# A change to a kernel

A Trainium2 kernel in raw Bass. Each change is traced through the code before it is run; then its result is given, and at the end why.

## The inputs

From the reference program:

~~~python
D_MODEL = 1024
BATCH = 1
SEQ = 512
DEPTH = 1
HEAD_DIM = 64
NSA_HEADS = 8
NSA_KV_HEADS = 2
SWA_HEADS = 8
SWA_KV_HEADS = 2
N_HEADS = NSA_HEADS + SWA_HEADS
MIX_WIDTH = N_HEADS * HEAD_DIM
CMP_LEN = 32
CMP_STRIDE = 16
CMP_HIDDEN = 128
SEL_LEN = 64
N_SEL = 16
NSA_WINDOW = 512
NSA_Q_BLOCK = 64
SWA_WINDOW = 128
SWA_Q_BLOCK = 128
D_FF = 2816
CONV_W = 3
PLE_DIM = 256
RMS_EPS = 1e-6
NEG_INF = -1e30
FORCE_BONUS = 1e6
NSA_Q_W = NSA_HEADS * HEAD_DIM
NSA_KV_W = NSA_KV_HEADS * HEAD_DIM
NSA_GATE_W = 3 * NSA_HEADS
SWA_Q_W = SWA_HEADS * HEAD_DIM
SWA_KV_W = SWA_KV_HEADS * HEAD_DIM
IN_SPLITS = [NSA_Q_W] + [NSA_KV_W] * 6 + [NSA_GATE_W, SWA_Q_W, SWA_KV_W, SWA_KV_W]
IN_WIDTH = sum(IN_SPLITS)
IN_SPLIT_POINTS = [int(v) for v in np.cumsum(IN_SPLITS)[:-1]]
DEPTH_2 = 2
CTX_LEN = 256
GRID_W = 64
N_MIXERS = 2
N_LAYERS_A = (DEPTH_2 + 1) // 2
N_LAYERS_B = DEPTH_2 // 2
BRANCH_WIDTH = D_MODEL
DA_HEAD_DIM = 64
DA_HEADS = BRANCH_WIDTH // (2 * DA_HEAD_DIM)
def setup_inputs(seed=0):
    out = dict(first_inputs(seed))
    for name, value in second_inputs(seed + 1).items():
        if name != "x":
            out[name + "_2"] = value
    return out
def setup_inputs(seed=0):
    import zlib
    import numpy as np
    out = dict(_drawn_inputs(seed))
    spreads = {}
    factors = {'cmp_pe_k': 8.0,
     'cmp_pe_v': 5.615,
     'attn_post_g': 3.562,
     'mlp_pre_g': 3.393,
     'conv_b': 8.0,
     'mlp_post_g': 5.152,
     'ada_b_2': 4.837,
     'pre_g_2': 3.731,
     'post_g_2': 4.706,
     'a_lambda_2': 3.996,
     'a_subln_g_2': 6.148,
     'b_qk_g_2': 8.0}
    for name, (base, spread) in spreads.items():
        noise = np.random.default_rng([zlib.crc32(name.encode()), seed]).standard_normal(out[name].shape)
        drawn = base * np.exp(spread * noise) if base else spread * noise
        out[name] = __import__('jax').numpy.asarray(drawn.astype(out[name].dtype))
    for name, factor in factors.items():
        out[name] = (out[name] * factor).astype(out[name].dtype)
    return out
~~~

## The kernel

This version passes the check below. Parts that the changes do not touch are left out, as marked.

~~~python
import math
import numpy as np
import concourse.bass as bass
from concourse import mybir
F32 = mybir.dt.float32
F32R = mybir.dt.float32r
I32 = mybir.dt.int32
ALU = mybir.AluOpType
ACT = mybir.ActivationFunctionType
AX = mybir.AxisListType
P = 128
S = 512
C = 256
D = 1024
KD = D // P
TX, TC = S // P, C // P
TA = TX + TC
T6 = TA * P
HD = 64
GD = 128
# ... lines 21 to 23 left out
PE_IN = 256
KP = PE_IN // P
# ... lines 26 to 29 left out
EPS = 1e-6
BIG = 1e30
LAM_INIT = 0.8 - 0.6 * math.exp(-0.3 * 0)
# ... lines 33 to 35 left out
Q_SCALES = [-(HD ** -0.5) / SLOPES[8 + i] for i in range(8)] + [-(HD ** -0.5) / SLOPES[i] for i in range(8)]
# ... lines 37 to 46 stand in the diff
        self.h, self.name, self.n, self.known, self.seen = nc.alloc_semaphore(name), name, 0, known, {}
    def up(self, event=None, by=1):
        self.n += by
        if event is not None:
            self.seen[event] = self.n
        return self.h, by
    def at(self, event):
        if self.known is None:
            return self.h, 1
        return self.h, self.known[self.name][event]
    def now(self):
        assert self.n > 0, self.name
        return self.h, self.n
# ... lines 60 to 82 left out
        self.nc, self.offset = nc, offset
    def tile(self, name, shape, dtype=F32):
        t = self.nc.alloc_sbuf_tensor_at(name, shape, dtype, offset=self.offset)
        self.offset += -(-4 * math.prod(shape[1:]) // 32) * 32
        return t
class Kernel:
    def __init__(self, nc, ins, outs, known):
        self.nc, self.ins, self.outs = nc, ins, outs
        self.sig = {n: Signal(nc, n, known) for n in SIGNALS}
        self.x_dram = nc.dram_tensor("x_scratch", [P, TX, D], F32).ap()
        self.gate_dram = nc.dram_tensor("gate_scratch", [3, D], F32).ap()
# ... lines 94 to 103 left out
    def lay_memory(self):
        nc = self.nc
        self.ps = nc.alloc_psum_tensor("ps", [P, 8, 512], F32)
# ... lines 107 to 109 left out
        self.ident, self.newton, self.small = m.tile("ident", [P, P]), m.tile("newton", [P, 8]), m.tile("small", [P, 8])
        self.ones, self.gsub = self.small[:, 0:1], self.small[:, 1:3]
        self.gx, self.cvec = m.tile("gx", [P, 4, KD]), m.tile("cvec", [P, 2, KD])
        self.halves, self.stat = m.tile("halves", [P, 2, 20]), m.tile("stat", [P, 2, 20])
        self.squares_y = m.tile("squares_y", [P, TX, 2])
        self.csil, self.adab = m.tile("csil", [P, 2, KD]), m.tile("adab", [P, 2, 3 * KD])
        self.postg, self.mod = m.tile("post_gains", [P, 2, KD]), m.tile("mod", [P, 4, 3 * KD])
# ... lines 117 to 120 left out
        self.acc, self.piece = m.tile("mod_acc", [P, 2, 512]), m.tile("mod_piece", [P, 3, 512])
# ... lines 122 to 163 left out
        self.y4 = m.tile("y4", [P, TX, D])
        self.post4 = m.tile("post4", [P, D])
        assert m.offset <= base + 32768
        m = Memory(nc, after_h)
        self.h6 = m.tile("h6_hi", [P, KD, T6], F32R), m.tile("h6_lo", [P, KD, T6], F32R)
        after_h6 = m.offset
        self.prow, self.pcol = m.tile("p_rows", [P, TX, PE_IN]), m.tile("p_cols", [P, KP, S])
# ... lines 171 to 176 stand in the diff
        self.v6, self.z6 = m.tile("v6", [P, 2, TA, P]), m.tile("z6", [P, T6])
        self.rot, self.rot2 = m.tile("rot6", [P, 4, 2, HD]), m.tile("rot6b", [P, 4, HD])
        assert m.offset <= after_h
# ... lines 180 to 188 left out
        m = Memory(nc, base + 8 * D)
        self.junkk, self.ssk = m.tile("junk_k", [P, GD]), m.tile("ssk", [P, 2, 12])
        m = Memory(nc, after_h - 32768)
        self.first_kv8 = m.tile("w_kv8_hi", [P, KD, 512], F32R), m.tile("w_kv8_lo", [P, KD, 512], F32R)
# ... lines 193 to 198 stand in the diff
        self.x7, self.post7 = m.tile("x7", [P, TA, D]), m.tile("post7", [P, 2, D])
        late = Memory(nc, m.offset)
        self.y7, self.tmp7 = m.tile("y7", [P, 2, D]), m.tile("tmp7", [P, 2, 512])
# ... lines 202 to 214 left out
    def x4(self, t):
        return self.x4a[:, t, :] if t < TX - 1 else self.x4b[:, :]
# ... lines 217 to 221 left out
        ins, w = self.ins, []
# ... lines 223 to 227 left out
        for nh in range(2):
# ... lines 229 to 232 left out
        for nh in range(2):
# ... lines 234 to 237 left out
        for nh in range(2):
            w.append((("gate", nh), [(0, 512, ins["w_ple_gate"][:, nh * 512:(nh + 1) * 512])], 0, KD))
        for hd in range(8):
            w.append((("head", hd), [(P * j, P, a_in[:, hd * P + j * D:hd * P + j * D + P]) for j in range(4)], 0, KD))
        for nh in range(2):
# ... lines 243 to 248 left out
        for nh in range(2):
# ... lines 250 to 263 left out
    def accs(self, layer, j):
        return self.acc1[:, j, :, :] if (layer, j) < (0, EARLY_MOD) else self.acc
    def xin(self):
        return self.ins["x"].rearrange("(t p) d -> p t d", p=P)
    def ctx_in(self):
# ... lines 269 to 274 stand in the diff
    def chunks(self, b, row4=4):
# ... lines 276 to 324 left out
def pool_program(k, pool):
# ... lines 326 to 330 left out
        pool.tensor_scalar(k.rows1[:, t, :], k.rows1[:, t, :], k.stat[:, 1, t:t + 1], None, ALU.mult).then_inc(*s["scaled"].up(("x1", t)))
    pair = 0
    for i, (tile, pieces, row0, chunks) in enumerate(k.weights):
# ... lines 334 to 336 left out
        for q in range(0, chunks, 2):
# ... lines 338 to 341 left out
            if q == 0:
                if tile == ("ff", 0):
                    pool.wait_ge(*s["o_lo"].at(6 * TX - 1))
                elif tile == ("kv8",):
                    pool.wait_ge(*s["y_lo"].at(7))
                elif k.before_in_slot[tile] is not None:
# ... lines 348 to 353 stand in the diff
                    pool.wait_ge(*s["roped8"].at(("kv8", TX + 1)))
            pool.tensor_scalar(hi, raw, 1.0, 0.0, ALU.mult, ALU.add).then_inc(*s["pool_step"].up())
            pool.wait_ge(*s["pool_step"].now())
            pool.tensor_tensor(lo, raw, hi, ALU.subtract).then_inc(*s["w_split"].up(pair))
# ... lines 358 to 367 left out
def pe_cols(k, pe, cols, tile, chunks, bank, c0, event, n=S):
# ... lines 369 to 373 left out
def pe_rows(k, pe, cols, tile, chunks, t, bank, c0, n, event, out0=0, start=True, stop=True, k0=0):
    for c in range(chunks):
        if c % 2 == 0:
            pe.wait_ge(*split_at(k, tile, c))
        a = [x[:, k0 + c, t * P:(t + 1) * P] for x in cols]
        m = three(pe, k.ps[:, bank, out0:out0 + n], a, k.hl(tile, c, c0, n), start and c == 0, stop and c == chunks - 1)
    m.then_inc(*k.sig["prod"].up(event))
def pe_turn(k, pe, row, bank, g, event):
    for j in range(4):
        c = (4 * g + j) * P
        m = pe.transpose(k.ps[:, bank, j * P:(j + 1) * P], row[:, c:c + P], k.ident[:, :])
    m.then_inc(*k.sig["turn_ps"].up(event))
# ... lines 386 to 415 left out
    return next(q for q in qs if slot in q.slots)
# ... lines 417 to 428 left out
    for hd in range(8):
        units += beside_units(hd)
    return units
def head_bank(k, unit):
    kind, hd, t = unit
    return EARLY[t] if kind == "row" and hd == 0 and t in EARLY else 5 + k.bank_order.index(unit) % 2
def head_read(unit):
    kind, hd, t = unit
# ... lines 437 to 628 left out
def pe_mod_sum(k, pe, layer, j, bank, c0=0):
# ... lines 630 to 632 left out
    for stream in range(2):
# ... lines 634 to 640 left out
    for stream in range(2):
# ... lines 642 to 650 left out
    def turn_out(t):
        pe.wait_ge(*s["scaled"].at(("out1", t)))
        if t == 0:
            pe.wait_ge(*s["o_lo"].at(6 * TX - 1))
        for g in range(2):
            if t > 0:
                pe.wait_ge(*s["turn_lo"].at(("h2", t - 1, g)))
            pe_turn(k, pe, k.rows1[:, t, :], 6 + g, g, ("h2", t, g))
# ... lines 659 to 664 left out
        for nh in range(2):
# ... lines 666 to 685 left out
def pe_gate_up(k, pe):
# ... lines 687 to 691 left out
    for j in range(1, N_FT):
        for i in range(4):
# ... lines 694 to 698 left out
            if i == 3 and j % 2 == 0:
                pe_mod_sum(k, pe, *GATE_UP_MOD[j // 2 - 1], bank)
                pe.wait_ge(*s["mod"].at(GATE_UP_MOD[j // 2 - 1]))
            pe_cols(k, pe, k.h1, ("ff", j), KD, bank, (i % 2) * FT + (i // 2) * P, ("ff", j, i))
def pe_down(k, pe):
    s = k.sig
    pe.wait_ge(*s["ff_lo"].at((N_FT - 1, 1)))
    pe_mod_end(k, pe, 0, 4)
    for nh in range(2):
        k0 = 0
        for i, c in enumerate(DOWN_PARTS):
# ... lines 710 to 794 stand in the diff
    m.then_inc(*s["head_turned"].up((hd, t)))
# ... lines 796 to 799 left out
        bank, i = head_bank(k, unit), k.bank_order.index(unit)
# ... lines 801 to 805 left out
        tile = ("head", h)
# ... lines 807 to 843 left out
def pe_head_at(k, pe, hd, i, j):
    s = k.sig
    if j == 0:
        pe.wait_ge(*s["head_mixed"].at((hd, i)))
# ... lines 848 to 854 stand in the diff
    m.then_inc(*s["head_at_ps"].up((hd, i, j)))
    k.at_before = (hd, i, j)
def pe_head_values(k, pe, hd, pair):
# ... lines 858 to 864 left out
        m = pe.matmul(out, k.v6[:, hd % 2, c, :], k.at6[:, c, :], start=c == chunks[0], stop=c == TA - 1)
# ... lines 866 to 886 stand in the diff
        for n in range(12):
# ... lines 888 to 901 left out
        for _ in beside:
# ... lines 903 to 907 left out
def pe_out0(k, pe):
    s = k.sig
    def turn_out(t):
        pe.wait_ge(*s["scaled"].at(("out3", t)))
        for g in range(2):
            if t > 0:
                pe.wait_ge(*s["turn_tmp"].at(("h8", t - 1, g)))
            pe_turn(k, pe, k.rows6[:, t % 2, :], 6 + g, g, ("h8", t, g))
# ... lines 916 to 919 left out
        for nh in range(2):
# ... lines 921 to 944 left out
    s, bank = k.sig, bank8(unit)
# ... lines 946 to 1028 left out
        half = len(chunks) // 2
# ... lines 1030 to 1046 left out
    for nh in range(2):
# ... lines 1048 to 1056 left out
        for nh in range(2):
# ... lines 1058 to 1061 left out
        for nh in range(2):
            part(t, nh, range(KD))
def act_turn(k, act, hi, bank, event, gain=None):
    s = k.sig
    act.wait_ge(*s["turn_ps"].at(event))
    if gain is None:
        act.activation(hi, k.chunks(bank), ACT.Copy, scale=1.0).then_inc(*s["turn_hi"].up(event))
        return
    for j in range(4):
        m = act.activation(hi[:, j, :], k.ps[:, bank, j * P:(j + 1) * P], ACT.Copy, scale=gain[:, j:j + 1])
    m.then_inc(*s["turn_hi"].up(event))
# ... lines 1073 to 1083 left out
def act_squares(k, act, x, junk, i, event):
    act.activation(junk[:, :], x, ACT.Square, accum_out=k.halves[:, 0, i:i + 1]).then_inc(*k.sig["sq"].up(event))
def act_scale(k, act, out, x, i, event):
    act.activation(out, x, ACT.Copy, scale=k.stat[:, 1, i:i + 1]).then_inc(*k.sig["scaled"].up(event))
# ... lines 1088 to 1098 left out
    s, ins = k.sig, k.ins
# ... lines 1100 to 1134 left out
    for _ in early[0]:
# ... lines 1136 to 1147 left out
    for _ in range(2):
# ... lines 1149 to 1155 left out
    for _ in early[1]:
# ... lines 1157 to 1203 left out
        before = quad_of(qs, slot - SLOTS_P)
# ... lines 1205 to 1274 left out
    def turn_out(t):
        for g in range(2):
            act_turn(k, act, k.h1[0][:, 4 * g:4 * g + 4, t * P:(t + 1) * P], 6 + g, ("h2", t, g), gain=k.gx[:, 1, 4 * g:4 * g + 4])
# ... lines 1278 to 1289 left out
    before = rows is not None and t > 0
# ... lines 1291 to 1306 left out
def act_gate_up(k, act):
# ... lines 1308 to 1313 left out
    mod = None
    for j in range(N_FT):
        if j % 2 == 0 and j < N_FT - 1:
            mod = act_mod_loads(k, act, *GATE_UP_MOD[j // 2], 2)
        for e in range(2):
# ... lines 1319 to 1327 left out
            act.activation(a_ps, a_ps, ACT.Tanh, scale=GELU_C).then_inc(*s["ff_th"].up((j, e)))
            act.wait_ge(*s["ff_gated"].at((j, e)))
            act.copy(k.g[0][:, f, :], u_ps).then_inc(*s["ff_hi"].up((j, e)))
            for _ in range(0 if j == N_FT - 1 else ((1, 3), (3, 2))[j % 2][e]):
                next(mod)
def act_mod_end(k, act, layer):
    s = k.sig
    for stream in range(2):
        n = 2 * layer + stream
# ... lines 1337 to 1343 stand in the diff
    act.wait_ge(*s["prod"].at(("ff", N_FT - 1, 3)))
    act.dma_start(k.post4[:, :], k.row(k.ins["mlp_post_g"])).then_inc(*s["post4_in"].up("all", 16))
    for t in range(TX - 1):
        act.dma_start(k.x4(t), k.x_dram[:, t, :]).then_inc(*s[f"x4_in{t}"].up("x", 16))
# ... lines 1348 to 1428 stand in the diff
        act.wait_ge(*s["head_valued"].at((hd - 2, 2)))
    act.copy(k.v6[:, hd % 2, t, :], k.ps[:, bank, 256:384]).then_inc(*s["head_v"].up((hd, t)))
def act_head_turned(k, act, hd, t):
    s, b, cols = k.sig, hd % 2, slice(t * P, (t + 1) * P)
    turned = k.ps[:, 7, :].rearrange("p (v n) -> p v n", v=4)
    act.wait_ge(*s["head_turned"].at((hd, t)))
    act.activation(k.q6[0:HD, b, :, cols], turned[0:HD, 0:2, :], ACT.Copy, scale=-(HD ** -0.5))
    act.activation(k.k6[:, b, :, cols], turned[:, 2:4, :], ACT.Copy, scale=1.0).then_inc(*s["head_hi"].up((hd, t)))
# ... lines 1437 to 1440 left out
        bank = head_bank(k, unit)
# ... lines 1442 to 1462 left out
    act.activation(x, k.outs6(), ACT.Ln, scale=1.0 / P, bias=k.lamt[:, 4:5]).then_inc(*s["head_ln"].up(hd))
    act.wait_ge(*s["head_ln"].at(hd))
    act.activation(x, x, ACT.Exp, scale=-0.5).then_inc(*s["head_rstd"].up(hd))
# ... lines 1466 to 1486 left out
def act_head_at(k, act, hd, i, j):
# ... lines 1488 to 1493 left out
    act.copy(k.at6[:, chunks[0]:chunks[-1] + 1, (t % 2) * P:(t % 2 + 1) * P],
# ... lines 1495 to 1512 stand in the diff
            for _ in range(n):
                next(beside, None)
# ... lines 1515 to 1538 left out
        for _ in beside:
# ... lines 1540 to 1556 left out
    def turn_out(t):
        gain, shift = k.modulated(1, t)
        for g in range(2):
            ks = slice(4 * g, 4 * g + 4)
            act_turn_shifted(k, act, k.h6[0][:, ks, t * P:(t + 1) * P], k.tmp7[:, g, :], 6 + g, ("h8", t, g),
                             ("h8", t - 1, g) if t > 0 else None, gain[:, ks], shift[:, ks])
# ... lines 1563 to 1585 left out
    s, bank = k.sig, bank8(("kv8", t))
# ... lines 1587 to 1602 left out
    s, bank = k.sig, bank8(unit)
    act.wait_ge(*s["prod"].at(unit))
    if unit[0] == "row8":
        _, pair, t = unit
# ... lines 1607 to 1699 left out
def dve_rsqrt(k, dve, out, ssq, count, event):
    for _ in dve_rsqrt_steps(k, dve, out, ssq, count, event):
        pass
def dve_inverse_rms(k, dve, i0, i1, event):
    dve_rsqrt(k, dve, k.stat[:, 1, i0:i1], k.halves[:, 0, i0:i1], D, event)
def dve_turn(k, dve, hi, lo, bank, event, gain=None):
    s = k.sig
    dve.wait_ge(*s["turn_hi"].at(event))
    if gain is None:
        dve.tensor_tensor(lo, k.chunks(bank), hi, ALU.subtract).then_inc(*s["turn_lo"].up(event))
        return
    for j in range(4):
        m = dve.scalar_tensor_tensor(lo[:, j, :], k.ps[:, bank, j * P:(j + 1) * P], gain[:, j:j + 1], hi[:, j, :], ALU.mult, ALU.subtract)
    m.then_inc(*s["turn_lo"].up(event))
def dve_turn_shifted(k, dve, hi, lo, tmp, event):
    s = k.sig
    dve.wait_ge(*s["turn_hi"].at(event))
    dve.tensor_tensor(lo, tmp.rearrange("p (k n) -> p k n", k=4), hi, ALU.subtract).then_inc(*s["turn_lo"].up(event))
# ... lines 1718 to 1743 left out
    for _ in dve_mod_steps(k, dve, 0, 0, 3):
# ... lines 1745 to 1770 left out
    for _ in dve_mod_steps(k, dve, 0, 1, 3):
# ... lines 1772 to 1825 left out
    gate = k.gates[:, :, g * 12:(g + 1) * 12].rearrange("p t (e b) -> p t e b", b=3)[:, :, :, 0]
# ... lines 1827 to 1885 left out
def dve_mod_steps(k, dve, layer, j, slots):
    s = k.sig
    yield
    for c in range(KD):
# ... lines 1890 to 1899 left out
        for stream in range(2):
            acc, w, piece = k.accs(layer, j)[:, stream, :], k.csil[:, stream, c:c + 1], k.pieces(layer, j)[:, i, :]
# ... lines 1902 to 1909 left out
def dve_mod_sum(k, dve, layer, j, bank, c0=0):
    s = k.sig
    dve.wait_ge(*s["acc_ps"].at((layer, j)))
    dve.tensor_tensor(k.mod[:, 2 * layer:2 * layer + 2, j * 4:j * 4 + 4], k.ps[:, bank, c0:c0 + 8].rearrange("p (s c) -> p s c", s=2),
                      k.adab[:, layer:layer + 1, j * 4:j * 4 + 4].to_broadcast([P, 2, 4]), ALU.add).then_inc(*s["mod"].up((layer, j)))
def dve_mod_end(k, dve, layer, bank):
    s = k.sig
    for stream in range(2):
        n = 2 * layer + stream
        m = k.mod[:, n, :]
        dve.wait_ge(*s["mod"].at((layer, 5)))
        dve.scalar_tensor_tensor(m[:, KD:2 * KD], m[:, KD:2 * KD], 1.0, k.gx[:, 2 + layer, :], ALU.add, ALU.mult)
        dve.tensor_tensor(m[:, 2 * KD:3 * KD], m[:, 2 * KD:3 * KD], k.postg[:, layer, :], ALU.mult).then_inc(*s["mod_end"].up(n))
# ... lines 1923 to 1929 stand in the diff
    dve_inverse_rms(k, dve, 2 * t, 2 * t + (2 if before else 1), (tag, t))
    dve.wait_ge(*s["rms"].at((tag, t)))
    for name, event in loads:
# ... lines 1933 to 1936 left out
    m.then_inc(*s["dve_step"].up())
# ... lines 1938 to 1942 left out
def dve_project_out(k, dve):
    s = k.sig
    def turn_out(t):
        for g in range(2):
            ks = slice(4 * g, 4 * g + 4)
            dve_turn(k, dve, *(x[:, ks, t * P:(t + 1) * P] for x in k.h1), 6 + g, ("h2", t, g), gain=k.gx[:, 1, ks])
# ... lines 1949 to 1955 left out
def dve_gate_up(k, dve):
    s = k.sig
    dve.wait_ge(*s["conv_in"].at("all"))
    mod = None
    for j in range(N_FT):
        if j % 2 == 0 and j < N_FT - 1:
            mod = dve_mod_steps(k, dve, *GATE_UP_MOD[j // 2], 2)
        if j % 2 == 0 and j > 0:
            dve_mod_sum(k, dve, *GATE_UP_MOD[j // 2 - 1], ff_bank(j, 3))
        for e in range(2):
# ... lines 1966 to 1968 left out
            dve.scalar_tensor_tensor(ce[:, 1:S], a_ps[:, 0:S - 1], k.conv[:, 1, f:f + 1], ce[:, 1:S], ALU.mult, ALU.add).then_inc(*s["dve_step"].up())
# ... lines 1970 to 1979 left out
            dve.tensor_tensor(k.g[1][:, f, :], u_ps, k.g[0][:, f, :], ALU.subtract).then_inc(*s["ff_lo"].up((j, e)))
            for _ in range(0 if j == N_FT - 1 else ((1, 3), (3, 2))[j % 2][e]):
                next(mod)
def dve_down(k, dve):
    s = k.sig
    dve_mod_end(k, dve, 0, 4)
    for b in DOWN_MOD.values():
# ... lines 1987 to 2044 stand in the diff
    shape = [P, n, half]
    a = sin.rearrange("p (o n) -> p o n", o=1)
    if s["dve_step"].n > 0:
        dve.wait_ge(*s["dve_step"].now())
# ... lines 2049 to 2051 left out
    dve.tensor_tensor(t2[:, :, half:2 * half], x[:, :, 0:half], a[:, :, half:2 * half].to_broadcast(shape), ALU.mult).then_inc(*s["dve_step"].up())
    dve.wait_ge(*s["dve_step"].now())
    if len(out.shape) == 3:
        return dve.tensor_tensor(out, t1, t2, ALU.add)
    dve.tensor_tensor(out[:, :, 1, :], t1, t2, ALU.add).then_inc(*s["dve_step"].up())
    dve.wait_ge(*s["dve_step"].now())
    return dve.tensor_tensor(out[:, :, 0, :], t1, t2, ALU.add)
def dve_head_rows(k, dve, hd, t):
    s = k.sig
# ... lines 2061 to 2069 stand in the diff
    turned = k.ps[:, 7, :].rearrange("p (v n) -> p v n", v=4)
    dve.wait_ge(*s["head_hi"].at((hd, t)))
    dve.scalar_tensor_tensor(k.q6[HD:P, b, :, cols], turned[HD:P, 0:2, :], -(HD ** -0.5), k.q6[0:HD, b, :, cols], ALU.mult, ALU.subtract)
    dve.tensor_tensor(k.k6lo[:, b, :, cols], turned[:, 2:4, :], k.k6[:, b, :, cols], ALU.subtract).then_inc(*s["head_ready"].up((hd, t)))
# ... lines 2074 to 2077 left out
        bank = head_bank(k, unit)
# ... lines 2079 to 2114 left out
def dve_head_y(k, dve, hd):
# ... lines 2116 to 2118 left out
    out = k.y6[:, hd, :] if hd < 7 else k.z6[:, :]
# ... lines 2120 to 2140 stand in the diff
            for _ in range(n):
                next(beside, None)
# ... lines 2143 to 2157 left out
        for _ in beside:
# ... lines 2159 to 2164 left out
def dve_out0(k, dve):
    s = k.sig
    def turn_out(t):
        for g in range(2):
            ks = slice(4 * g, 4 * g + 4)
            dve_turn_shifted(k, dve, *(x[:, ks, t * P:(t + 1) * P] for x in k.h6), k.tmp7[:, g, :], ("h8", t, g))
# ... lines 2171 to 2206 left out
    s, step, bank = k.sig, k.sig["dve_step"], bank8(unit)
# ... lines 2208 to 2212 left out
    _, pair, t = unit
    half = GD // 2
# ... lines 2215 to 2232 left out
    dve.tensor_reduce(f[:, 0:1], bank_view(k, [0, 1], P, 384), AX.XY, ALU.max).then_inc(*s["dve_step"].up())
# ... lines 2234 to 2256 left out
    half = GD // 2
# ... lines 2258 to 2278 left out
    for _ in dve_roots8(k, dve, 0):
# ... lines 2280 to 2316 left out
    for name, hd in (("a", HD), ("b", GD)):
# ... lines 2318 to 2348 left out
    ins = {n: nc.dram_tensor("in_" + n, a.shape, mybir.dt.from_np(a.dtype), kind="ExternalInput").ap()
           for n, a in arrays.items()}
    outs = {"out": nc.dram_tensor("out_0", (S, D), F32, kind="ExternalOutput").ap()}
# ... lines 2352 to 2358 left out
    for _ in range(2):
# ... lines 2360 to 2363 left out
~~~

## The check

Each version is built for the chip and then run in the instruction-level simulator with its race detector on. The run must end, and the outputs must be finite and agree with the reference within bounds. A version can fail by a data race, a semaphore race, a deadlock, NaN or inf, wrong values, a read of memory that it has not written, or a refusal by the build. The simulator fills memory that was never written with NaN and refuses most reads of bytes that still belong to an earlier tile.

## Change 1, to the kernel above

~~~diff
--- before.py
+++ after.py
@@ -37,10 +37,12 @@
 SLOTS_P = 8
 EARLY_MOD = 2
 GATE_UP_MOD = ((0, 2), (0, 3), (0, 4), (0, 5), (1, 0))
-DOWN_MOD = {6: (1, 1), 12: (1, 2), 18: (1, 3), 24: (1, 4), 30: (1, 5)}
+DOWN_MOD = {8: (1, 1), 14: (1, 2), 22: (1, 3), 28: (1, 4)}
+GATE_MOD = (1, 5)
+GATE_MOD_CHUNKS = (1, 1, 1, 2, 2, 1, 0, 0)
 CMP_AT = 3 * CMP_W
 CMP_PAD = 7 * CMP_W
-DOWN_PARTS = (8, 6, 4, 4)
+DOWN_PARTS = (4, 4, 6, 8)
 Y0 = TA + 2
 class Signal:
     def __init__(self, nc, name, known):
@@ -171,6 +173,9 @@
         self.wple, self.th = m.tile("w_ple", [P, KP, D]), m.tile("gate_tanh", [P, 2, 512])
         self.ctx5, self.junk5 = m.tile("ctx5", [P, TC, D]), m.tile("junk5", [P, D])
         self.x4b, self.tmp5 = m.tile("x4b", [P, D]), m.tile("tmp5", [P, 2, 512])
+        self.lam_in, self.lam_junk = m.tile("lam_in", [P, 4 * HD]), m.tile("lam_junk", [P, 2, HD])
+        self.end_col = m.tile("end_col", [P, P])
+        after_gate = m.offset
         m = Memory(nc, base)
         self.rows6 = Memory(nc, base).tile("rows6", [P, 2, D])
         self.y6, self.p6 = m.tile("y6", [P, 7, T6]), m.tile("p6", [P, 3, T6])
@@ -193,6 +198,7 @@
         m = Memory(nc, after_h6)
         self.q6, self.k6 = m.tile("q6", [P, 2, 2, T6], F32R), m.tile("k6_hi", [P, 2, 2, T6], F32R)
         self.k6lo, self.at6 = m.tile("k6_lo", [P, 2, 2, T6], F32R), m.tile("p6_turned", [P, TA, 256])
+        assert m.offset >= after_gate
         self.cosa, self.sina, self.lamt = m.tile("cos_a", [P, TX, HD // 2]), m.tile("sin_a", [P, TX, HD]), m.tile("lam", [P, 8])
         self.st6 = m.tile("st6", [P, 4, 8])
         m = Memory(nc, after_h6)
@@ -269,6 +275,8 @@
         return self.ins["ctx_2"].rearrange("(t p) d -> p t d", p=P)
     def row(self, v):
         return v.rearrange("(a n) -> a n", a=1).partition_broadcast(P)
+    def end_place(self, n):
+        return self.acc[0:KD, n, 0:P] if n < 2 else self.end_col[0:KD, :]
     def modulated(self, layer, t):
         m = self.mod[:, 2 * layer + (t >= TX), :]
         return m[:, KD:2 * KD], m[:, 0:KD]
@@ -348,6 +356,10 @@
                     pool.wait_ge(*s["prod"].at(product_behind(k.before_in_slot[tile])))
                 if tile == ("ff", 1):
                     pool.wait_ge(*s["rms"].at(("y1", "x", TX - 1)))
+                if tile == ("gate", 1):
+                    pool.wait_ge(*s["y_added"].at(TX - 1))
+                if tile == ("head", 1):
+                    pool.wait_ge(*s["rms"].at(("x4", TX - 1)))
                 if tile == ("q8", 0):
                     pool.wait_ge(*s["rms"].at(("y3", "x", TA - 1)))
                 if tile == ("z8", 0):
@@ -710,85 +722,105 @@
             for t in range(TX):
                 if nh == 1 and i == 0:
                     pe.wait_ge(*s["y_half"].at((0, t)))
+                if nh == 1 and i == 3 and t == TX - 1:
+                    pe.wait_ge(*s["mod"].at((1, 4)))
+                    pe_gate_turn_in(k, pe, 0)
                 pe_rows(k, pe, k.g, ("down", nh, i), c, t, t, 0, 512, ("down", nh, i, t), start=k0 == 0, stop=k0 + c == KF, k0=k0)
                 b = DOWN_MOD.get((4 * nh + i) * TX + t)
                 if b is not None:
                     pe.wait_ge(*(s["mod"].at((1, b[1] - 1)) if b != (1, 1) else s["end_copied"].at(1)))
                     pe_mod_sum(k, pe, *b, 4)
             k0 += c
+GATE_UNITS = [(t, nh) for nh in range(2) for t in range(TX)]
+def gate_before(u, back=2):
+    return GATE_UNITS[u - back] if u >= back else None
+def pe_gate_turn_in(k, pe, t):
+    s = k.sig
+    pe.wait_ge(*s["y_added"].at(t))
+    for g in range(2):
+        if t > 0:
+            pe.wait_ge(*s["turn_lo"].at(("in2", t - 1, g)))
+        pe_turn(k, pe, k.x4(t), 4 + g, g, ("in2", t, g))
+def out_turn_bank(t, g):
+    return 6 if g == 0 else 7 if t >= TX else 5
+def pe_gate_turn_out(k, pe, t):
+    s = k.sig
+    row = k.y4[:, t, :] if t < TX else k.ctx5[:, t - TX, :]
+    pe.wait_ge(*s["scaled"].at(("h6", t)))
+    for g in range(2):
+        if t == TX:
+            pe.wait_ge(*s["pcol"].at(g))
+        elif t == 0 and g == 1:
+            pe.wait_ge(*s["turn_lo"].at(("in2", TX - 1, 1)))
+        else:
+            pe.wait_ge(*s["turn_tmp"].at(("h6", {TX + 1: TX, 0: TX + 1}.get(t, t - 1), g)))
+        pe_turn(k, pe, row, out_turn_bank(t, g), g, ("h6", t, g))
 def pe_gate(k, pe):
     s = k.sig
-    def turn_in(t):
-        pe.wait_ge(*s["y_added"].at(t))
-        for g in range(2):
-            if t == 0:
-                pe.wait_ge(*s["mod"].at((1, 5)))
+    for u, (t, nh) in enumerate(GATE_UNITS):
+        if u + 1 < TX:
+            pe_gate_turn_in(k, pe, u + 1)
+        pe.wait_ge(*s["turn_lo"].at(("in2", t, 1)))
+        before = gate_before(u)
+        pe.wait_ge(*(s["gate_th"].at(before) if before is not None else s["y_half"].at((1, u))))
+        pe_rows(k, pe, k.h6, ("gate", nh), KD, t, u % 2, 0, 512, ("gate", t, nh))
+        if u == 0:
+            pe.wait_ge(*s["p_in"].at("all"))
+            for c in range(KP):
+                for j in range(TX):
+                    m = pe.transpose(k.ps[:, 6 + c, j * P:(j + 1) * P], k.prow[:, j, c * P:(c + 1) * P], k.ident[:, :])
+                m.then_inc(*s["p_ps"].up(c))
+            pe.wait_ge(*s["pcol"].at(1))
+        pe.wait_ge(*(s["gate_x"].at(before) if before is not None else s["y_half"].at((1, 2 + u))))
+        for c in range(KP):
+            m = pe.matmul(k.ps[:, 2 + u % 2, :], k.pcol[:, c, t * P:(t + 1) * P], k.wple[:, c, nh * 512:(nh + 1) * 512],
+                          start=c == 0, stop=c == KP - 1)
+        m.then_inc(*s["ple_ps"].up((t, nh)))
+        if u in (2, 3):
+            pe_gate_turn_out(k, pe, TX + u - 2)
+        if u >= 5:
+            pe_gate_turn_out(k, pe, u - 5)
+        if u == 6:
+            pe.wait_ge(*s["turn_lo"].at(("in2", TX - 1, 0)))
+            pe_mod_sum(k, pe, *GATE_MOD, 4)
+        if u == 7:
+            pe_mod_end(k, pe, 1, 4)
+EARLY = {TX: 4, TX + 1: 0, 0: 2, 1: 1, 2: 3}
+FIRST_ORDER = (TX, TX + 1, 0, 1, 2, 3)
+def tile_before(hd, t):
+    if hd == 0:
+        i = FIRST_ORDER.index(t)
+        return (0, FIRST_ORDER[i - 1]) if i > 0 else None
+    return (hd, t - 1) if t > 0 else (hd - 1, FIRST_ORDER[-1] if hd == 1 else TA - 1)
+def last_tile(hd):
+    return FIRST_ORDER[-1] if hd == 0 else TA - 1
+def pe_heads_first(k, pe):
+    s = k.sig
+    def row(t):
+        pe.wait_ge(*s["turn_lo"].at(("h6", t, 1)))
+        if t in EARLY:
+            bank = EARLY[t]
+            if bank == 4:
+                pe.wait_ge(*s["end_copied"].at(2))
             else:
-                pe.wait_ge(*s["turn_lo"].at(("in2", t - 1, g)))
-            pe_turn(k, pe, k.x4(t), 4 + g, g, ("in2", t, g))
-    def turn_p():
-        pe.wait_ge(*s["p_in"].at("all"))
-        for c in range(KP):
-            for t in range(TX):
-                m = pe.transpose(k.ps[:, 6 + c, t * P:(t + 1) * P], k.prow[:, t, c * P:(c + 1) * P], k.ident[:, :])
-            m.then_inc(*s["p_ps"].up(c))
-        pe.wait_ge(*s["pcol"].at(0))
-        pe_mod_end(k, pe, 1, 6)
-    outs = []
-    def turn_out(t):
-        row = k.y4[:, t, :] if t < TX else k.ctx5[:, t - TX, :]
-        pe.wait_ge(*s["scaled"].at(("h6", t)))
-        for g in range(2):
-            if not outs:
-                pe.wait_ge(*(s["end_copied"].at(2) if g == 0 else s["pcol"].at(1)))
-            else:
-                pe.wait_ge(*s["turn_tmp"].at(("h6", outs[-1], g)))
-            pe_turn(k, pe, row, 6 + g, g, ("h6", t, g))
-        outs.append(t)
-    pe.wait_ge(*s["y_half"].at((1, TX - 1)))
-    turn_in(0)
-    for t in range(TX):
-        if t + 1 < TX:
-            if t + 1 == 1:
-                pe.wait_ge(*s["y_added"].at(1))
-                turn_p()
-            turn_in(t + 1)
-        pe.wait_ge(*s["turn_lo"].at(("in2", t, 1)))
-        for nh in range(2):
-            if t > 0:
-                pe.wait_ge(*s["gate_th"].at((t - 1, nh)))
-            pe_rows(k, pe, k.h6, ("gate", nh), KD, t, nh, 0, 512, ("gate", t, nh))
-            pe.wait_ge(*s["pcol"].at(1))
-            if t > 0:
-                pe.wait_ge(*s["gate_x"].at((t - 1, nh)))
-            for c in range(KP):
-                m = pe.matmul(k.ps[:, 2 + nh, :], k.pcol[:, c, t * P:(t + 1) * P], k.wple[:, c, nh * 512:(nh + 1) * 512],
-                              start=c == 0, stop=c == KP - 1)
-            m.then_inc(*s["ple_ps"].up((t, nh)))
-            if t >= 2 and nh == 1:
-                turn_out(TX + t - 2)
-            if t >= 2 and nh == 0:
-                turn_out(t - 2)
-    turn_out(TX - 2)
-    pe_heads_ahead(k, pe)
-    turn_out(TX - 1)
-def pe_heads_ahead(k, pe):
-    s = k.sig
-    for t, b in ((0, 0), (1, 1), (2, 2), (TX, 3), (TX + 1, 4)):
-        pe.wait_ge(*s["turn_lo"].at(("h6", t, 1)))
-        if b < 2:
-            pe.wait_ge(*s["gate_th"].at((TX - 1, b)))
-        elif b < 4:
-            pe.wait_ge(*s["gate_x"].at((TX - 1, b - 2)))
+                pe.wait_ge(*s["gate_th" if bank < 2 else "gate_x"].at((TX - 2 + bank % 2, 1)))
         else:
-            pe.wait_ge(*s["turn_lo"].at(("in2", TX - 1, 0)))
-        pe_rows(k, pe, k.h6, ("head", 0), KD, t, b, 0, 384, ("row", 0, t))
-EARLY = {0: 0, 1: 1, 2: 2, TX: 3, TX + 1: 4}
+            bank = head_bank(k, ("row", 0, t))
+        pe_rows(k, pe, k.h6, ("head", 0), KD, t, bank, 0, 384, ("row", 0, t))
+    row(TX)
+    row(TX + 1)
+    pe_gate_turn_out(k, pe, TX - 1)
+    pe.wait_ge(*s["turn_tmp"].at(("h6", TX + 1, 1)))
+    for i, t in enumerate(FIRST_ORDER[2:]):
+        pe_head_turn(k, pe, 0, FIRST_ORDER[i])
+        row(t)
+    for t in FIRST_ORDER[4:]:
+        pe_head_turn(k, pe, 0, t)
 def pe_head_turn(k, pe, hd, t):
     s = k.sig
     pe.wait_ge(*s["head_roped" if t < TX else "head_plain"].at((hd, t)))
-    if (hd, t) != (0, 0):
-        pe.wait_ge(*s["head_ready"].at((hd, t - 1) if t > 0 else (hd - 1, TA - 1)))
+    if tile_before(hd, t) is not None:
+        pe.wait_ge(*s["head_ready"].at(tile_before(hd, t)))
     for v in range(4):
         x = k.rot[:, v, :, :].rearrange("p a n -> p (a n)")
         m = pe.transpose(k.ps[:, 7, v * P:(v + 1) * P], x, k.ident[:, :])
@@ -848,7 +880,7 @@
     if s["head_at_ps"].n > 0:
         pe.wait_ge(*s["head_at"].at(k.at_before))
     else:
-        pe.wait_ge(*s["head_v"].at((0, TX + 1)))
+        pe.wait_ge(*s["head_v"].at((0, TX)))
     for a, c in enumerate(head_turns(i)[j]):
         c0 = c * P if HEAD_TILES[i] < TX else (c - TX) * P
         m = pe.transpose(k.ps[:, 4, a * P:(a + 1) * P], k.p6[:, i % 2, c0:c0 + P], k.ident[:, :])
@@ -866,21 +898,16 @@
     m.then_inc(*s["head_valued"].up((hd, pair)))
 def pe_heads(k, pe):
     s = k.sig
-    for t in range(TA):
-        if t == 3:
-            pe.wait_ge(*s["turn_lo"].at(("h6", TX - 1, 1)))
-            pe_rows(k, pe, k.h6, ("head", 0), KD, t, head_bank(k, ("row", 0, t)), 0, 384, ("row", 0, t))
-        if t > 0:
-            pe_head_turn(k, pe, 0, t - 1)
-    pe_head_turn(k, pe, 0, TA - 1)
+    pe_heads_first(k, pe)
     pe.wait_ge(*s["lam"].at("lam"))
     for hd in range(8):
         beside = pe_beside(k, pe, hd)
         def fill(n):
             for _ in range(n):
                 next(beside, None)
-        pe.wait_ge(*s["head_ready"].at((hd, TA - 1)))
+        pe.wait_ge(*s["head_ready"].at((hd, last_tile(hd))))
         if hd == 0:
+            pe.wait_ge(*s["head_v"].at((0, TX + 1)))
             for t in EARLY:
                 if t < TX:
                     pe.wait_ge(*s["head_roped"].at((0, t)))
@@ -1337,7 +1364,7 @@
         if n == 3:
             continue
         act.wait_ge(*s["end_copied"].at(n))
-        act.dma_start(k.gate_dram[n, :].rearrange("(k p) -> k p", k=KD), k.acc[0:KD, stream, 0:P]).then_inc(*s["gate_out"].up(n, 16))
+        act.dma_start(k.gate_dram[n, :].rearrange("(k p) -> k p", k=KD), k.end_place(n)).then_inc(*s["gate_out"].up(n, 16))
 def act_down(k, act):
     s = k.sig
     act_mod_end(k, act, 0)
@@ -1348,81 +1375,94 @@
     loads = (step for b in DOWN_MOD.values() for step in act_mod_loads(k, act, *b, 3))
     for nh in range(2):
         if nh == 0:
-            for _ in range(2 * (KD + 1) + 4):
+            for _ in range(2 * (KD + 1) + 1):
                 next(loads)
         else:
             for _ in loads:
                 pass
         for t in range(TX):
+            if nh == 1 and t == TX - 1:
+                act_gate_turn_in(k, act, 0)
             act.wait_ge(*s["prod"].at(("down", nh, 3, t)))
             half = k.y4[:, t, nh * 512:(nh + 1) * 512]
             act.activation(half, k.ps[:, t, :], ACT.Square, accum_out=k.squares_y[:, t, nh:nh + 1]).then_inc(*s["act_step"].up())
             act.wait_ge(*s["act_step"].now())
             act.activation(half, k.ps[:, t, :], ACT.Copy).then_inc(*s["y_half"].up((nh, t)))
     act.dma_start(k.x4(TX - 1), k.x_dram[:, TX - 1, :]).then_inc(*s[f"x4_in{TX - 1}"].up("x", 16))
+def act_gate_turn_in(k, act, t):
+    for g in range(2):
+        act_turn(k, act, k.h6[0][:, 4 * g:4 * g + 4, t * P:(t + 1) * P], 4 + g, ("in2", t, g))
+def act_gate_turn_out(k, act, t):
+    gain, shift = k.modulated(0, t)
+    for g in range(2):
+        ks = slice(4 * g, 4 * g + 4)
+        before = {TX: None, TX + 1: TX, 0: TX + 1}.get(t, t - 1)
+        act_turn_shifted(k, act, k.h6[0][:, ks, t * P:(t + 1) * P], k.tmp5[:, g, :], out_turn_bank(t, g), ("h6", t, g),
+                         ("h6", before, g) if before is not None else None, gain[:, ks], shift[:, ks])
+def act_gate_squares(k, act, t):
+    s = k.sig
+    act.wait_ge(*s["gate_x"].at((t, 1)))
+    act.dma_start(k.x_dram[:, t, :], k.x4(t)).then_inc(*s["x_out"].up(("4", t), 16))
+    act_squares(k, act, k.x4(t), k.y4[:, t, :], t, ("x4", t))
+def act_gate_scale(k, act, t):
+    act.wait_ge(*k.sig["rms"].at(("x4", t)))
+    act_scale(k, act, k.y4[:, t, :], k.x4(t), t, ("h6", t))
+def act_gate_context(k, act):
+    s = k.sig
+    act.wait_ge(*s["ctx_in"].at("all"))
+    for t in range(TC):
+        if t > 0:
+            act.wait_ge(*s["sq"].at(("ctx", t - 1)))
+        act_squares(k, act, k.ctx5[:, t, :], k.junk5, TX + t, ("ctx", t))
+    act.wait_ge(*s["rms"].at("ctx"))
+    for t in range(TC):
+        act_scale(k, act, k.ctx5[:, t, :], k.ctx5[:, t, :], TX + t, ("h6", TX + t))
 def act_gate(k, act):
     s = k.sig
     act.dma_start(k.prow[:, :, :], k.ins["p"].rearrange("(t p) d -> p t d", p=P)).then_inc(*s["p_in"].up("all", 16))
     act.dma_start(k.wple[:, :, :], k.ins["w_ple"].rearrange("(k p) n -> p k n", p=P)).then_inc(*s["p_in"].up("all", 16))
     act.dma_start(k.ctx5[:, :, :], k.ctx_in()).then_inc(*s["ctx_in"].up("all", 16))
-    def turn_in(t):
-        for g in range(2):
-            act_turn(k, act, k.h6[0][:, 4 * g:4 * g + 4, t * P:(t + 1) * P], 4 + g, ("in2", t, g))
-    outs = []
-    def turn_out(t):
-        gain, shift = k.modulated(0, t)
-        for g in range(2):
-            ks = slice(4 * g, 4 * g + 4)
-            act_turn_shifted(k, act, k.h6[0][:, ks, t * P:(t + 1) * P], k.tmp5[:, g, :], 6 + g, ("h6", t, g),
-                             ("h6", outs[-1], g) if outs else None, gain[:, ks], shift[:, ks])
-        outs.append(t)
-    def norm_x(t):
-        act.wait_ge(*s["gate_x"].at((t, 1)))
-        act_squares(k, act, k.x4(t), k.y4[:, t, :], t, ("x4", t))
-        act.wait_ge(*s["rms"].at(("x4", t)))
-        act_scale(k, act, k.y4[:, t, :], k.x4(t), t, ("h6", t))
-    def norm_context():
-        act.wait_ge(*s["ctx_in"].at("all"))
-        for t in range(TC):
-            if t > 0:
-                act.wait_ge(*s["sq"].at(("ctx", t - 1)))
-            act_squares(k, act, k.ctx5[:, t, :], k.junk5, TX + t, ("ctx", t))
-        act.wait_ge(*s["rms"].at("ctx"))
-        for t in range(TC):
-            act_scale(k, act, k.ctx5[:, t, :], k.ctx5[:, t, :], TX + t, ("h6", TX + t))
-    turn_in(0)
-    for t in range(TX):
-        if t + 1 < TX:
-            if t + 1 == 1:
-                for c in range(KP):
-                    act.wait_ge(*s["p_ps"].at(c))
-                    act.copy(k.pcol[:, c, :], k.ps[:, 6 + c, :]).then_inc(*s["pcol"].up(c))
-                act_mod_end(k, act, 1)
-            turn_in(t + 1)
-        for nh in range(2):
-            act.wait_ge(*s["prod"].at(("gate", t, nh)))
-            if t > 0:
-                act.wait_ge(*s["gate_x"].at((t - 1, nh)))
-            act.activation(k.th[:, nh, :], k.ps[:, nh, :], ACT.Tanh, scale=0.5).then_inc(*s["gate_th"].up((t, nh)))
-            if t >= 2 and nh == 1:
-                turn_out(TX + t - 2)
-            if t >= 2 and nh == 0:
-                turn_out(t - 2)
-        act.wait_ge(*s["gate_x"].at((t, 1)))
-        act.dma_start(k.x_dram[:, t, :], k.x4(t)).then_inc(*s["x_out"].up(("4", t), 16))
-        if t > 0:
-            norm_x(t - 1)
-        else:
-            norm_context()
-    turn_out(TX - 2)
-    norm_x(TX - 1)
-    turn_out(TX - 1)
+    loads = act_mod_loads(k, act, *GATE_MOD, 3)
+    next(loads)
+    for u, (t, nh) in enumerate(GATE_UNITS):
+        if u + 1 < TX:
+            act_gate_turn_in(k, act, u + 1)
+        if u == 0:
+            act.dma_start(k.cosa[:, :, :], k.ins["cos_a"]).then_inc(*s["tabs_in"].up("all", 16))
+            act.dma_start(k.sina[:, :, :], k.ins["sin_a"]).then_inc(*s["tabs_in"].up("all", 16))
+            act.dma_start(k.lam_in[:, :], k.row(k.ins["a_lambda_2"])).then_inc(*s["tabs_in"].up("all", 16))
+            for c in range(KP):
+                act.wait_ge(*s["p_ps"].at(c))
+                act.copy(k.pcol[:, c, :], k.ps[:, 6 + c, :]).then_inc(*s["pcol"].up(c))
+        if u == 1:
+            act_gate_context(k, act)
+        if u == 4:
+            act.wait_ge(*s["lam"].at("dots"))
+            act.activation(k.lamt[:, 2:4], k.lamt[:, 0:2], ACT.Exp).then_inc(*s["act_step"].up("lam"))
+        if u >= 5:
+            act_gate_squares(k, act, u - 5)
+            act_gate_scale(k, act, u - 5)
+        act.wait_ge(*s["prod"].at(("gate", t, nh)))
+        if gate_before(u) is not None:
+            act.wait_ge(*s["gate_x"].at(gate_before(u)))
+        act.activation(k.th[:, u % 2, :], k.ps[:, u % 2, :], ACT.Tanh, scale=0.5).then_inc(*s["gate_th"].up((t, nh)))
+        if u in (2, 3):
+            act_gate_turn_out(k, act, TX + u - 2)
+        if 5 <= u < 7:
+            act_gate_turn_out(k, act, u - 5)
+        for _ in range(GATE_MOD_CHUNKS[u]):
+            next(loads)
+    act_gate_squares(k, act, TX - 1)
+    act_gate_turn_out(k, act, TX - 2)
+    act_gate_scale(k, act, TX - 1)
+    act_mod_end(k, act, 1)
 def act_head_rows(k, act, hd, t):
     s = k.sig
     bank = head_bank(k, ("row", hd, t))
     act.wait_ge(*s["prod"].at(("row", hd, t)))
     if t >= TX:
-        act.wait_ge(*s["head_turned"].at((hd, t - 1)))
+        if tile_before(hd, t) is not None:
+            act.wait_ge(*s["head_turned"].at(tile_before(hd, t)))
         x = k.ps[:, bank, 0:256].rearrange("p (v o n) -> p v o n", v=4, o=1)
         act.copy(k.rot[:, :, :, :], x.to_broadcast([P, 4, 2, HD])).then_inc(*s["head_plain"].up((hd, t)))
     if hd >= 2 and t == 0:
@@ -1495,18 +1535,14 @@
              k.ps[:, 4, 0:P * len(chunks)].rearrange("p (c n) -> p c n", n=P)).then_inc(*s["head_at"].up((hd, i, j)))
 def act_heads(k, act):
     s = k.sig
-    act.wait_ge(*s["turn_lo"].at(("h6", TX - 1, 1)))
-    act.wait_ge(*s["x_out"].at(("4", TX - 1)))
-    act.dma_start(k.cosa[:, :, :], k.ins["cos_a"]).then_inc(*s["tabs_in"].up("all", 16))
-    act.dma_start(k.sina[:, :, :], k.ins["sin_a"]).then_inc(*s["tabs_in"].up("all", 16))
-    act.dma_start(k.p6[:, 0, 0:4 * HD], k.row(k.ins["a_lambda_2"])).then_inc(*s["tabs_in"].up("all", 16))
-    act.wait_ge(*s["lam"].at("dots"))
-    act.activation(k.lamt[:, 2:4], k.lamt[:, 0:2], ACT.Exp).then_inc(*s["act_step"].up("lam"))
-    for t in range(TA):
-        act_head_rows(k, act, 0, t)
-        if t > 0:
-            act_head_turned(k, act, 0, t - 1)
-    act_head_turned(k, act, 0, TA - 1)
+    act_head_rows(k, act, 0, FIRST_ORDER[0])
+    act_gate_turn_out(k, act, TX - 1)
+    for i, t in enumerate(FIRST_ORDER):
+        if i > 0:
+            act_head_rows(k, act, 0, t)
+            act_head_turned(k, act, 0, FIRST_ORDER[i - 1])
+    act_head_turned(k, act, 0, FIRST_ORDER[-1])
+    act.wait_ge(*s["gate_out"].at(2))
     for hd in range(8):
         beside = act_beside(k, act, hd)
         def fill(n):
@@ -1923,7 +1959,7 @@
         if n == 3:
             continue
         dve.wait_ge(*s["end_ps"].at(n))
-        dve.tensor_copy(k.acc[0:KD, stream, 0:P], k.ps[0:KD, bank, 0:P]).then_inc(*s["end_copied"].up(n))
+        dve.tensor_copy(k.end_place(n), k.ps[0:KD, bank, 0:P]).then_inc(*s["end_copied"].up(n))
 def dve_add(k, dve, tag, t, x, yt, bank, gain, before, loads):
     s = k.sig
     dve.wait_ge(*s["sq"].at((tag, "y", t)))
@@ -1987,58 +2023,79 @@
         for _ in dve_mod_steps(k, dve, *b, 3):
             pass
         dve_mod_sum(k, dve, *b, 4)
-    dve.wait_ge(*s["y_half"].at((1, TX - 1)))
-    dve.tensor_tensor(k.stat[:, 0, Y0:Y0 + TX], k.squares_y[:, :, 0], k.squares_y[:, :, 1], ALU.add).then_inc(*s["dve_step"].up())
+    for t in range(TX):
+        if t == 2:
+            dve_gate_turn_in(k, dve, 0)
+        if t < TX - 1:
+            dve_gate_y(k, dve, t)
+def dve_gate_y(k, dve, t):
+    s = k.sig
+    y0 = Y0 + t
+    dve.wait_ge(*s["y_half"].at((1, t)))
+    dve.tensor_tensor(k.stat[:, 0, y0:y0 + 1], k.squares_y[:, t, 0:1], k.squares_y[:, t, 1:2], ALU.add).then_inc(*s["dve_step"].up())
     dve.wait_ge(*s["dve_step"].now())
-    dve_rsqrt(k, dve, k.stat[:, 1, Y0:Y0 + TX], k.stat[:, 0, Y0:Y0 + TX], D, "y")
+    dve_rsqrt(k, dve, k.stat[:, 1, y0:y0 + 1], k.stat[:, 0, y0:y0 + 1], D, ("y", t))
+    dve.wait_ge(*s["post4_in"].at("all"))
+    dve.wait_ge(*s[f"x4_in{t}"].at("x"))
+    dve.wait_ge(*s["rms"].at(("y", t)))
+    dve.scalar_tensor_tensor(k.y4[:, t, :], k.y4[:, t, :], k.stat[:, 1, y0:y0 + 1], k.post4[:, :], ALU.mult, ALU.mult).then_inc(*s["dve_step"].up())
+    dve.wait_ge(*s["dve_step"].now())
+    dve.tensor_tensor(k.x4(t), k.x4(t), k.y4[:, t, :], ALU.add).then_inc(*s["y_added"].up(t))
+def dve_gate_turn_in(k, dve, t):
+    for g in range(2):
+        ks = slice(4 * g, 4 * g + 4)
+        dve_turn(k, dve, *(x[:, ks, t * P:(t + 1) * P] for x in k.h6), 4 + g, ("in2", t, g))
+def dve_gate_turn_out(k, dve, t):
+    for g in range(2):
+        ks = slice(4 * g, 4 * g + 4)
+        dve_turn_shifted(k, dve, *(x[:, ks, t * P:(t + 1) * P] for x in k.h6), k.tmp5[:, g, :], ("h6", t, g))
+def dve_gate_rms(k, dve, t):
+    dve.wait_ge(*k.sig["sq"].at(("x4", t)))
+    dve_inverse_rms(k, dve, t, t + 1, ("x4", t))
 def dve_gate(k, dve):
     s = k.sig
-    def add_y(t):
-        dve.wait_ge(*s["post4_in"].at("all"))
-        dve.wait_ge(*s[f"x4_in{t}"].at("x"))
-        dve.wait_ge(*s["rms"].at("y"))
-        dve.scalar_tensor_tensor(k.y4[:, t, :], k.y4[:, t, :], k.stat[:, 1, Y0 + t:Y0 + t + 1], k.post4[:, :], ALU.mult, ALU.mult).then_inc(*s["dve_step"].up())
-        dve.wait_ge(*s["dve_step"].now())
-        dve.tensor_tensor(k.x4(t), k.x4(t), k.y4[:, t, :], ALU.add).then_inc(*s["y_added"].up(t))
-    def turn_in(t):
-        for g in range(2):
-            ks = slice(4 * g, 4 * g + 4)
-            dve_turn(k, dve, *(x[:, ks, t * P:(t + 1) * P] for x in k.h6), 4 + g, ("in2", t, g))
-    def turn_out(t):
-        for g in range(2):
-            ks = slice(4 * g, 4 * g + 4)
-            dve_turn_shifted(k, dve, *(x[:, ks, t * P:(t + 1) * P] for x in k.h6), k.tmp5[:, g, :], ("h6", t, g))
-    add_y(0)
-    turn_in(0)
-    for t in range(TX):
-        if t + 1 < TX:
-            if t + 1 == 1:
-                add_y(1)
-                dve_mod_end(k, dve, 1, 6)
-            turn_in(t + 1)
-        for nh in range(2):
-            if nh == 0 and t + 2 < TX:
-                add_y(t + 2)
-            dve.wait_ge(*s["gate_th"].at((t, nh)))
-            dve.wait_ge(*s["ple_ps"].at((t, nh)))
-            dve.scalar_tensor_tensor(k.th[:, nh, :], k.th[:, nh, :], 1.0, k.ps[:, 2 + nh, :], ALU.add, ALU.mult).then_inc(*s["dve_step"].up())
-            dve.wait_ge(*s["dve_step"].now())
-            half = k.x4(t)[:, nh * 512:(nh + 1) * 512]
-            dve.scalar_tensor_tensor(half, k.th[:, nh, :], 0.5, half, ALU.mult, ALU.add).then_inc(*s["gate_x"].up((t, nh)))
-            if t >= 2 and nh == 1:
-                turn_out(TX + t - 2)
-            if t >= 2 and nh == 0:
-                turn_out(t - 2)
-        if t > 0:
-            dve.wait_ge(*s["sq"].at(("x4", t - 1)))
-            dve_inverse_rms(k, dve, t - 1, t, ("x4", t - 1))
-        else:
+    mod = dve_mod_steps(k, dve, *GATE_MOD, 3)
+    next(mod)
+    for u, (t, nh) in enumerate(GATE_UNITS):
+        if u + 1 < TX:
+            dve_gate_turn_in(k, dve, u + 1)
+        if u == 0:
+            dve_gate_y(k, dve, TX - 1)
+        if u == 1:
             dve.wait_ge(*s["sq"].at(("ctx", TC - 1)))
             dve_inverse_rms(k, dve, TX, TA, "ctx")
-    turn_out(TX - 2)
-    dve.wait_ge(*s["sq"].at(("x4", TX - 1)))
-    dve_inverse_rms(k, dve, TX - 1, TX, ("x4", TX - 1))
-    turn_out(TX - 1)
+        if u >= 5:
+            dve_gate_rms(k, dve, u - 5)
+        if u == 6:
+            dve_mod_sum(k, dve, *GATE_MOD, 4)
+        dve.wait_ge(*s["gate_th"].at((t, nh)))
+        dve.wait_ge(*s["ple_ps"].at((t, nh)))
+        dve.scalar_tensor_tensor(k.th[:, u % 2, :], k.th[:, u % 2, :], 1.0, k.ps[:, 2 + u % 2, :], ALU.add, ALU.mult).then_inc(*s["dve_step"].up())
+        dve.wait_ge(*s["dve_step"].now())
+        half = k.x4(t)[:, nh * 512:(nh + 1) * 512]
+        dve.scalar_tensor_tensor(half, k.th[:, u % 2, :], 0.5, half, ALU.mult, ALU.add).then_inc(*s["gate_x"].up((t, nh)))
+        if u in (2, 3):
+            dve_gate_turn_out(k, dve, TX + u - 2)
+        if 5 <= u < 7:
+            dve_gate_turn_out(k, dve, u - 5)
+        for _ in range(GATE_MOD_CHUNKS[u]):
+            next(mod)
+        if u == 3:
+            dve_lambda(k, dve)
+        if u == 4:
+            dve.wait_ge(*s["act_step"].at("lam"))
+            dve.tensor_scalar(k.lamt[:, 0:1], k.lamt[:, 3:4], LAM_INIT, k.lamt[:, 2:3], ALU.subtract, ALU.subtract).then_inc(*s["lam"].up("lam"))
+    dve_gate_rms(k, dve, TX - 1)
+    dve_gate_turn_out(k, dve, TX - 2)
+    dve_mod_end(k, dve, 1, 4)
+def dve_lambda(k, dve):
+    s = k.sig
+    dve.wait_ge(*s["tabs_in"].at("all"))
+    for j in range(2):
+        m = dve.tensor_tensor_reduce(k.lam_junk[:, j, :], k.lam_in[:, 2 * j * HD:(2 * j + 1) * HD],
+                                     k.lam_in[:, (2 * j + 1) * HD:(2 * j + 2) * HD], 1.0, 0.0, ALU.mult, ALU.add, k.lamt[:, j:j + 1])
+    m.then_inc(*s["lam"].up("dots"))
+    dve.memset(k.lamt[:, 4:5], EPS)
 def dve_rope(k, dve, out, t1, t2, x, cos, sin, half):
     s = k.sig
     n = x.shape[1]
@@ -2061,9 +2118,8 @@
     dve.wait_ge(*s["head_v"].at((hd, t)))
     if t < TX:
         x = k.ps[:, head_bank(k, ("row", hd, t)), 0:256].rearrange("p (v n) -> p v n", v=4)
-        prev = (hd, t - 1) if t > 0 else (hd - 1, TA - 1)
-        if prev[0] >= 0:
-            dve.wait_ge(*s["head_turned"].at(prev))
+        if tile_before(hd, t) is not None:
+            dve.wait_ge(*s["head_turned"].at(tile_before(hd, t)))
         dve_rope(k, dve, k.rot[:, :, :, :], k.rot[:, :, 0, :], k.rot2[:, :, :], x, k.cosa[:, t, :], k.sina[:, t, :], HD // 2).then_inc(*s["head_roped"].up((hd, t)))
 def dve_head_turned(k, dve, hd, t):
     s, b, cols = k.sig, hd % 2, slice(t * P, (t + 1) * P)
@@ -2120,21 +2176,14 @@
     dve.scalar_tensor_tensor(out, k.z6[:, :], k.gsub[:, 1:2], k.y6sq(hd), ALU.mult, ALU.mult).then_inc(*s["head_y"].up(hd))
 def dve_heads(k, dve):
     s = k.sig
-    dve.wait_ge(*s["tabs_in"].at("all"))
-    for j in range(2):
-        m = dve.tensor_tensor_reduce(k.rot2[:, j, :], k.p6[:, 0, 2 * j * HD:(2 * j + 1) * HD],
-                                     k.p6[:, 0, (2 * j + 1) * HD:(2 * j + 2) * HD], 1.0, 0.0, ALU.mult, ALU.add, k.lamt[:, j:j + 1])
-    m.then_inc(*s["lam"].up("dots"))
-    dve.wait_ge(*s["lam"].at("dots"))
-    dve.memset(k.lamt[:, 4:5], EPS)
-    dve.wait_ge(*s["act_step"].at("lam"))
-    dve.tensor_scalar(k.lamt[:, 0:1], k.lamt[:, 3:4], LAM_INIT, k.lamt[:, 2:3], ALU.subtract, ALU.subtract).then_inc(*s["lam"].up("lam"))
     dve.wait_ge(*s["lam"].at("lam"))
-    for t in range(TA):
+    dve_gate_turn_out(k, dve, TX - 1)
+    for i, t in enumerate(FIRST_ORDER):
         dve_head_rows(k, dve, 0, t)
-        if t > 0:
-            dve_head_turned(k, dve, 0, t - 1)
-    dve_head_turned(k, dve, 0, TA - 1)
+        if i > 0:
+            dve_head_turned(k, dve, 0, FIRST_ORDER[i - 1])
+    dve_head_turned(k, dve, 0, FIRST_ORDER[-1])
+    dve.wait_ge(*s["x_out"].at(("4", TX - 1)))
     for hd in range(8):
         beside = dve_beside(k, dve, hd)
         def fill(n):
~~~

### Trace

1. Hunks in order.
- `DOWN_MOD` drops (1,5) and moves its indices; `GATE_MOD` and `GATE_MOD_CHUNKS` are new; `DOWN_PARTS` is (4,4,6,8).
- New tiles `lam_in`, `lam_junk`, `end_col`, and an assert on `after_gate`.
- `end_place`: acc rows for n<2, `end_col` for n=2.
- Pool: two new waits, on `("gate", 1)` and `("head", 1)`.
- PE: `pe_gate_turn_in(0)` moves inside down; gate order is nh-outer; `out_turn_bank` uses banks 5, 6, 7; the first head runs its tiles in order 4,5,0,1,2,3.
- ACT and DVE mirror this; the rms event for y is per tile; lambda and the tables move into gate; the `x_out` wait moves to DVE and a `gate_out` wait is added on ACT.

2. Space. After h6 the gate tiles take prow 4096, pcol 4096, wple 8192, th 4096, ctx5 8192, junk5 4096, x4b 4096, tmp5 4096 = 40960, then 1024+512+512 = 43008. The heads take q6, k6, k6lo at 12288 each and at6 6144 = 43008. `assert m.offset >= after_gate` holds with equality, so cosa, sina and lamt lie clear of every gate tile. Loading them at u=0 does not touch gate data.

3. Modulation counts. A block takes 9 nexts (gate_up: 1+3+3+2). In gate: one priming next plus 1+1+1+2+2+1 = 9, finished at u=5; `dve_mod_sum(GATE_MOD)` comes at u=6. ACT takes the same counts. In down, ACT takes 19 of 36 before nh=0's halves. Block 2's loads need DVE past `mod_sum(1,1)`, which needs PE index 8 (nh=0, i=2, t=0), and no ACT half gates that. The rest need index 22 (nh=1, i=1, t=2), gated by `y_half((0,t))`, already issued by ACT. No cycle in the printed lines.

4. Does the turn inside down deadlock? At (1,3,3) PE waits `mod (1,4)`, whose sum PE issued at index 28 = (1,3,0), then `y_added(0)`. DVE gives that after `y_half((1,0))`, which ACT gives from `prod ("down",1,3,0)`. ACT reaches `act_gate_turn_in(k, act, 0)` at t=3, after halves 0..2. DVE does y 0, y 1, turn_in 0, y 2. All of it proceeds.

5. Is h6 written while down still reads g? ACT and DVE write h6 tile 0 after `turn_ps`, which follows down (1,3,2) on PE; the PE page says matmuls complete in program order. Left over is (1,3,3), reading g chunks 14..21, columns 384..511. g is 22·2048 = 45056 bytes a half, 90112 in all, and h6 through tmp5 is 49152+40960 = 90112, so g plausibly starts at after_h; its allocation line is left out. The late load of x4b, at after_h+81920, fits that too.
If so, the remaining reads lie at 1536..2047 modulo 2048. h6 tile 0 writes k·3072..+512, with lo at 24576 = 12·2048, which is 0..511 or 1024..1535 modulo 2048. The bytes are disjoint. This depends on an unseen base; the printed lines show no overlap.

6. Gate, u=0. ple bank 2 waits `y_half((1,2))`, gate bank 0 waits `y_half((1,0))`; u=1 takes (1,3) and (1,1). prow, wple and ctx5 DMAs are issued after ACT's last half, so after every down product. `p_in` is waited at its full count. Pool's `("gate",1)` wait needs `y_added(3)`, which DVE gives in u=0 with no need of gate 1's weights; PE first needs those at u=4.

7. Middle, u=2..4. `scaled(("h6", TX))` comes from the context at u=1, where DVE answers `rms "ctx"`. Banks 6 and 7 wait `pcol`; TX+1 waits `turn_tmp` of TX. h6 tiles 4 and 5 are not read by gate. DVE's lambda at u=3 waits `tabs_in` at all three DMAs (48); ACT's Exp at u=4 follows `dots`, and DVE then waits `act_step "lam"`. The wait dropped before the memset guarded column 4, which neither reduce touches.

8. End, u=5..7. Turn-out 0 at u=5 overwrites h6 tile 0 after gate (0,1) at u=4, in PE order. `scaled(("h6",0))` needs gate_x (0,1) = u=4 and DVE's rms at u=5: both precede. Bank 5 first waits `turn_lo (in2,3,1)`; bank 6 waits `turn_tmp (h6,5,0)`. At u=6 DVE sits in mod_sum until PE issues it after turn-out 1; that turn-out needs rms 1, given just before. At u=7 `pe_mod_end` on bank 4 waits for `mod_end` (2), which DVE raises after mod (1,5). ACT then does squares 3, turn-out 2, scale 3, and DVE rms 3, turn-out 2: the orders agree. th is rewritten only after `gate_x` of u-2.

9. First head. Row 4 uses bank 4 after `end_copied(2)`; row 5 bank 0 after gate_th (2,1); row 0 bank 2 after gate_x (2,1); row 1 bank 1 after gate_th (3,1); row 2 bank 3 after gate_x (3,1). Each is that bank's last reader. Row 3 on bank 5 or 6 starts after `turn_lo (h6,3,1)`. Bank 7's first head turn waits `turn_tmp (h6,5,1)`.
Trip: ACT row 4, turn-out 3, row 5 (waits head_turned 4), turned 4. DVE turn-out 3, row 4, row 5, turned 4. PE turn 4, row 0, turn 5 (waits head_ready 4). The last trips are turns 2 and 3. `tile_before(1,0)` gives (0,3), matching the last turned tile.

10. Overlays with x_out still in flight. k6lo covers x4b (24576..36864 against 32768..36864), and DVE writes it before waiting `x_out`. Head 0 writes b=0 only, 24576..30720; x4b lies wholly past 32768, in b=1's part 30720..36864. DVE waits `x_out` at its last count before head 1's tiles, so that closes. at6 covers end_col; ACT, its writer, waits `gate_out(2)`. k6 and q6 b=0 cover wple, pcol and th, whose readers finished before row 4's `end_copied(2)`. v6 b=0 reaches below base+32768, over what is probably post4, last read at y 3. p6's first write is on left-out lines.

11. New operands. The DVE copy from PSUM partitions 0..7 into `end_col` is fp32 and legal, and its DMA waits `end_copied(2)`. `lam_in` is written by DMA before the reduce reads it. The [P,1] y columns at stat 8..11 each carry their own rms event.

12. Weighing. No deadlock, bank conflict or unwritten read turned up in the printed order. The riskiest new access is h6 tile 0 written beside down (1,3,3)'s read of g; the 2048-byte phase closes it if g starts at after_h. The next is k6lo against x4b's DMA, closed by the b=0 stride of 6144. The forecast is a pass, with a data race as the main alternative.

Verdict before the run: it passes the check (chance of passing: 71 in 100).

### Result

The version passed the check. It also gave the right result on a Trainium2 chip.

## Why change 1 passed

A near version failed with a data race:

~~~text
RaceCondition: Single-core race (core 0)
WRITE(p6_turned_150) without proper synchronization with prior op READ(end_col_126) that updates gate_out to 48, but this WRITE only waited on gate_out >= 32. The prior op is SDMA packets on HWDGE queue of Activation (qActDynamicHW) engines 0,1,2,3,4,5,6,7 (#145 on engine 0).
Prior Instruction I-12194 : ACT DMACopy wait:S[end_copied]>=3 out=[dt.float32@gate_scratch_set+2048:[[128, 8], [1, 128]]] in=[dt.float32@end_col_126_set:[[128, 8], [1, 128]]] queue=qActDynamicHW mode=Copy oob_is_err=True cce_op=AluOpType.bypass single_packet=False ant_dge_precooked=True  update:S[gate_out]+=16
[cut]
~~~

From that version to this one:

~~~diff
--- before.py
+++ after.py
@@ -1543,4 +1543,5 @@
             act_head_turned(k, act, 0, FIRST_ORDER[i - 1])
     act_head_turned(k, act, 0, FIRST_ORDER[-1])
+    act.wait_ge(*s["gate_out"].at(2))
     for hd in range(8):
         beside = act_beside(k, act, hd)
~~~

The place where it could most easily have broken is `end_col`. The new layout puts it at bytes 42496 to 43008 past `after_h6`, and `at6` (`p6_turned`) spans 36864 to 43008 from the same base, so `end_col` lies inside the last chunk of `at6`. The DMA in `act_mod_end` reads it through `k.end_place(n)` and raises `gate_out` to 48.

ACT issues that DMA and later copies into `at6`. Being issued earlier on the same engine does not order the copy behind the DMA's read; the Trainium skill's DMA page gives the full completion count as the proof that a DMA has landed.

The line that keeps it right is `act.wait_ge(*s["gate_out"].at(2))`, placed before the head loop and so before any `at6` write. The near version differs only by lacking it. Its message names the pair: `WRITE(p6_turned_150)` against `READ(end_col_126)`, with the write having "only waited on gate_out >= 32". That covers the first two gate DMAs but not the third, which I-12194 issued after `S[end_copied]>=3`. The writing instruction's line is cut; it is likely the `act.copy(k.at6...` in `act_head_at`.

The assert on `after_gate` checks the extent, not the timing.

The trace in hindsight. Step 10 decided it: "at6 covers end_col; ACT, its writer, waits `gate_out(2)`" is the pair in the near version's message. Step 12 nevertheless ranked h6 against g first and left this pair out. The recount agrees: both layouts end at 43008, the b=0 stride is 6144, and `gate_out` needs 48.

Step 5 guessed where g starts, and step 10 guessed where post4 lies and left p6's first write to unseen lines. The pass shows no race reported at those places under the checker, and it settles the deadlock questions of steps 3, 4 and 8. It does not confirm the guessed addresses. The chip run gave the right result; it does not show that each overlap is ordered.

To carry over. When a change adds a tile that a DMA reads late and whose bytes a later tile reuses, check that the later tile's writer waits for that DMA's full completion count, even when the same engine issued the DMA.
